# A change to a kernel

A Trainium2 kernel in Tile for eight cores. Each change is traced through the code before it is run; then its result is given, and at the end why.

## The reference

~~~python
import jax, jax.numpy as jnp
from jax import lax
import numpy as np
D_MODEL = 1024
BATCH = 1
SEQ = 1024
DEPTH = 1
D_PLE = 256
GLA_HEADS = 4
GLA_DK = 64
GLA_DV = 128
GLA_KEY = GLA_HEADS * GLA_DK
GLA_VAL = GLA_HEADS * GLA_DV
GLA_GATE_RANK = 16
GLA_GATE_NORM = 16.0
GLA_CHUNK = 64
POOL_WINDOWS = (2, 4, 8, 16)
POOL_GROUPS = len(POOL_WINDOWS)
POOL_WIDTH = D_MODEL - GLA_VAL
POOL_GC = POOL_WIDTH // POOL_GROUPS
D_MIX = GLA_VAL + POOL_WIDTH
D_IN = 2 * GLA_KEY + 2 * GLA_VAL + GLA_GATE_RANK + POOL_WIDTH
D_FF = ((8 * D_MODEL + 3 * 256 - 1) // (3 * 256)) * 256
EPS = 1e-6
kernel_name = "hybrid_gla_multiscale_pool_block"
def rmsnorm(x, g):
    xf = x.astype(jnp.float32)
    y = xf * lax.rsqrt(jnp.mean(xf * xf, axis=-1, keepdims=True) + EPS)
    return (y * g.astype(jnp.float32)).astype(x.dtype)
def gla_chunked(q, k, v, gk):
    B, T, H, DK = q.shape
    DV = v.shape[-1]
    C = GLA_CHUNK
    N = T // C
    def to_chunks(a):
        return a.astype(jnp.float32).reshape(B, N, C, H, a.shape[-1]).transpose(1, 0, 3, 2, 4)
    qc = to_chunks(q) * (DK ** -0.5)
    kc = to_chunks(k)
    vc = to_chunks(v)
    bc = jnp.cumsum(to_chunks(gk), axis=3)
    mask = jnp.tril(jnp.ones((C, C), dtype=bool))[:, :, None]
    def step(S, inp):
        qi, ki, vi, bi = inp
        diff = bi[:, :, :, None, :] - bi[:, :, None, :, :]
        decay = jnp.exp(jnp.where(mask, diff, -jnp.inf))
        attn = jnp.einsum('bhid,bhjd,bhijd->bhij', qi, ki, decay)
        o = jnp.einsum('bhij,bhjv->bhiv', attn, vi) + \
            jnp.einsum('bhid,bhdv->bhiv', qi * jnp.exp(bi), S)
        b_last = bi[:, :, -1, :]
        S = jnp.exp(b_last)[..., None] * S + jnp.einsum(
            'bhjd,bhjv->bhdv', ki * jnp.exp(b_last[:, :, None, :] - bi), vi)
        return S, o
    S0 = jnp.zeros((B, H, DK, DV), jnp.float32)
    _, o = lax.scan(step, S0, (qc, kc, vc, bc))
    return o.transpose(1, 0, 3, 2, 4).reshape(B, T, H, DV)
def multiscale_pool(u, w_pool, pool_scale):
    B, T, _ = u.shape
    uf = u.astype(jnp.float32).reshape(B, T, POOL_GROUPS, POOL_GC)
    cs = jnp.cumsum(uf, axis=1)
    t = jnp.arange(T)
    outs = []
    for gi, w in enumerate(POOL_WINDOWS):
        c = cs[:, :, gi]
        prev = jnp.pad(c, ((0, 0), (w, 0), (0, 0)))[:, :T]
        cnt = jnp.minimum(t + 1, w).astype(jnp.float32)[None, :, None]
        outs.append((c - prev) / cnt - uf[:, :, gi])
    pooled = jnp.stack(outs, axis=2)
    y = jnp.einsum('btgc,gcd->btgd', pooled, w_pool.astype(jnp.float32))
    y = y.reshape(B, T, POOL_WIDTH) * pool_scale.astype(jnp.float32)
    return y.astype(u.dtype)
def setup_float32(seed: int = 0) -> dict:
    key = jax.random.key(0)
    ks = jax.random.split(key, 20)
    f32 = jnp.float32
    def nrm(k, shape, fan_in):
        return jax.random.normal(k, shape, f32) * (fan_in ** -0.5)
    def gain(k, shape):
        return 1.0 + 0.02 * jax.random.normal(k, shape, f32)
    return {
        "x": jax.random.normal(ks[0], (BATCH, SEQ, D_MODEL), f32),
        "p": jax.random.normal(ks[1], (DEPTH, BATCH, SEQ, D_PLE), f32),
        "ln_mix": gain(ks[2], (DEPTH, D_MODEL)),
        "w_in": nrm(ks[3], (DEPTH, D_MODEL, D_IN), D_MODEL),
        "w_gate_lr": nrm(ks[4], (DEPTH, GLA_GATE_RANK, GLA_KEY), GLA_GATE_RANK),
        "b_gate": 0.1 * jax.random.normal(ks[5], (DEPTH, GLA_KEY), f32),
        "gla_norm": gain(ks[6], (DEPTH, GLA_DV)),
        "w_pool": nrm(ks[7], (DEPTH, POOL_GROUPS, POOL_GC, POOL_GC), POOL_GC),
        "pool_scale": gain(ks[8], (DEPTH, POOL_WIDTH)),
        "w_out": nrm(ks[9], (DEPTH, D_MIX, D_MODEL), D_MIX),
        "ln_ffn": gain(ks[10], (DEPTH, D_MODEL)),
        "w_ffn_gate": nrm(ks[11], (DEPTH, D_MODEL, D_FF), D_MODEL),
        "w_ffn_up": nrm(ks[12], (DEPTH, D_MODEL, D_FF), D_MODEL),
        "w_ffn_down": nrm(ks[13], (DEPTH, D_FF, D_MODEL), D_FF),
        "ln_ple": gain(ks[14], (DEPTH, D_MODEL)),
        "w_ple_gate": nrm(ks[15], (DEPTH, D_MODEL, D_MODEL), D_MODEL),
        "w_ple_proj": nrm(ks[16], (DEPTH, D_PLE, D_MODEL), D_PLE),
        "ln_final": gain(ks[17], (D_MODEL,)),
    }
def reference_float32(x, p, ln_mix, w_in, w_gate_lr, b_gate, gla_norm, w_pool, pool_scale,
              w_out, ln_ffn, w_ffn_gate, w_ffn_up, w_ffn_down, ln_ple, w_ple_gate,
              w_ple_proj, ln_final):
    B, T, _ = x.shape
    splits = np.cumsum([GLA_KEY, GLA_KEY, GLA_VAL, GLA_VAL, GLA_GATE_RANK]).tolist()
    h = x
    for i in range(DEPTH):
        a = rmsnorm(h, ln_mix[i])
        z = a @ w_in[i]
        q, k, v, g_out, g_lr, u = jnp.split(z, splits, axis=-1)
        gk = jax.nn.log_sigmoid((g_lr @ w_gate_lr[i] + b_gate[i]).astype(jnp.float32)) / GLA_GATE_NORM
        o = gla_chunked(q.reshape(B, T, GLA_HEADS, GLA_DK),
                        k.reshape(B, T, GLA_HEADS, GLA_DK),
                        v.reshape(B, T, GLA_HEADS, GLA_DV),
                        gk.reshape(B, T, GLA_HEADS, GLA_DK))
        o = rmsnorm(o, gla_norm[i]).reshape(B, T, GLA_VAL).astype(h.dtype)
        o = o * jax.nn.silu(g_out)
        y_pool = multiscale_pool(u, w_pool[i], pool_scale[i])
        mix = jnp.concatenate([o, y_pool], axis=-1) @ w_out[i]
        h = h + mix
        f = rmsnorm(h, ln_ffn[i])
        h = h + (jax.nn.silu(f @ w_ffn_gate[i]) * (f @ w_ffn_up[i])) @ w_ffn_down[i]
        e = rmsnorm(h, ln_ple[i])
        h = h + jax.nn.sigmoid(e @ w_ple_gate[i]) * (p[i].astype(h.dtype) @ w_ple_proj[i])
    return rmsnorm(h, ln_final)
_drawn_inputs = setup_float32
def setup_float32(seed=0):
    import zlib
    import numpy as np
    out = dict(_drawn_inputs(seed))
    spreads = {}
    factors = {'ln_mix': 3.132,
     'b_gate': 3.434,
     'gla_norm': 66.372,
     'pool_scale': 59.291,
     'ln_ffn': 13.971,
     'ln_ple': 200.0,
     'ln_final': 23.755,
     'w_ple_gate': 24.136,
     'p': 8.0,
     'w_ple_proj': 8.0}
    for name, (base, spread) in spreads.items():
        noise = np.random.default_rng([zlib.crc32(name.encode()), seed]).standard_normal(out[name].shape)
        drawn = base * np.exp(spread * noise) if base else spread * noise
        out[name] = __import__('jax').numpy.asarray(drawn.astype(out[name].dtype))
    for name, factor in factors.items():
        out[name] = (out[name] * factor).astype(out[name].dtype)
    return out
def setup_inputs():
    return {k: jnp.asarray(v).astype(jnp.bfloat16) for k, v in setup_float32(0).items()}
def reference(**inputs):
    out = reference_float32(**{k: v.astype(jnp.float32) for k, v in inputs.items()})
    return jax.tree.map(lambda v: v.astype(jnp.bfloat16), out)
~~~

## The kernel

This version passes the check below. Lines that stand in the diff are not repeated here, as marked.

~~~python
import ml_dtypes
import numpy as np
from concourse import bass, mybir
from concourse.libnrt import (
    PhysicalAddress,
# ... lines 6 to 11 stand in the diff
OP = mybir.AluOpType
AF = mybir.ActivationFunctionType
AX = mybir.AxisListType
SYNC = mybir.DependencyInfo(mybir.DependencyClass.Sync, mybir.DependencyReason.DATA)
ALL = ("core_a", "core_b", "hbm")
EPS = 1e-6
WINDOWS = (2, 4, 8, 16)
def input_shard_spec():
    return {
        "x": (None, ALL, None),
        "p": (None, None, ALL, None),
        "w_ffn_gate": (None, None, "hbm"),
        "w_ffn_up": (None, None, "hbm"),
        "w_ffn_down": (None, "hbm", None),
    }
def _shared_constants():
    t = np.arange(128)
    upto = lambda n: (t[:, None] <= n).astype(np.float32)
    tri = (t[:, None] <= t[None, :]).astype(np.float32)
    ref = np.where(t < 64, 31, 95)
# ... lines 32 to 38 stand in the diff
    for core in range(8):
        for g, w in enumerate(WINDOWS):
            for i in range(128):
                cnt = min(core * 128 + i + 1, w)
                for j in range(i - cnt + 1, i + 1):
                    if j >= 0:
                        out[core, j, g * 128 + i] += 1.0 / cnt
                    else:
                        out[core, (core - 1) * 16 + 16 + j, 512 + g * 128 + i] += 1.0 / cnt
                out[core, i, g * 128 + i] -= 1.0
    return out.astype(ml_dtypes.bfloat16)
def _prefix_tables():
    out = np.zeros((8, 128, 72), np.float32)
    for core in range(8):
        for r in range(8):
            for s in range(8):
                out[core, :, r * 8 + s] = float(r < s < core)
# ... lines 56 to 61 stand in the diff
    V, A, G, T = nc.vector, nc.scalar, nc.gpsimd, nc.tensor
    with (
        tc.sbuf_pool(name="sb", bufs=1) as P,
        tc.psum_pool(name="ps", bufs=1) as PS,
    ):
        def sb(name, shape, dt=BF, tag=None):
            return P.tile(shape, dt, name=name, tag=tag or name)
        def mm(name="mm"):
            return PS.tile([128, 512], F32, name=name, tag="mm", bufs=4)
        def acc(name="acc"):
            return PS.tile([128, 512], F32, name=name, tag="acc", bufs=2)
# ... lines 73 to 95 stand in the diff
            for k in range(0, 8, 8 // ks):
# ... lines 97 to 106 stand in the diff
        load_win(0, 256)
        load_win(1552, 2064, 4)
        ptb = sb("ptb", [128, 1024])
        load(ptb[:], nc.inline_tensor(_pool_tables().reshape(1024, -1), name="pool_tbl")[bass.ds(pid * 128, 128)])
# ... lines 111 to 120 stand in the diff
        wg_d = ins["w_ffn_gate"][0].rearrange("(k p) n -> p k n", p=128)
        wu_d = ins["w_ffn_up"][0].rearrange("(k p) n -> p k n", p=128)
# ... lines 123 to 132 stand in the diff
        load(pt[:], ins["p"][0, 0])
        wpp = sb("wpp", [128, 2, 1024])
        load(wpp[:], ins["w_ple_proj"][0].rearrange("(k p) n -> p k n", p=128))
        wpg = sb("wpg", [128, 8, 1024])
        wpg_d = ins["w_ple_gate"][0].rearrange("(k p) n -> p k n", p=128)
        for k in range(8):
            load(wpg[:, k], wpg_d[:, k])
        lnf = sb("lnf", [128, 1024])
# ... lines 141 to 167 stand in the diff
            shared_outs=[t[:] for t in (blast_all, st_all, ut_all, f_recv, d_recv)],
            sems=5,
        ) as cc:
            s_bl, s_st, s_ut, s_f, s_d = cc.sems
            def to_partner(dst, src, sem):
                for arm in tc.SwitchCoreId([ENG.Pool], n=128):
                    d = arm.pa.phys ^ 1
                    pa = PhysicalAddress.from_phys(d)
                    cc.remote_dma_fused([bass.RemoteDMATransfer(
# ... lines 177 to 193 stand in the diff
            ps = mm("glr_ps")
            for k in range(8):
# ... lines 196 to 201 stand in the diff
            V.scalar_tensor_tensor(lg[:], in0=ps[:, 0:256], scalar=r1[:], in1=bg[:], op0=OP.mult, op1=OP.add)
            la = sb("la", [128, 256], F32)
            A.activation(la[:], lg[:], AF.Abs)
            A.activation(la[:], la[:], AF.Exp, scale=-1.0)
# ... lines 206 to 235 stand in the diff
                T.matmul(sps[b:b + 64, (h // 2) * 128:(h // 2) * 128 + 128], lhsT=khat[:, h * 64:h * 64 + 64],
                         rhs=v[:, h * 128:h * 128 + 128], start=True, stop=True)
            st = sb("st", [128, 256])
# ... lines 239 to 273 stand in the diff
                                blast_all[:, :, j].unsqueeze(1).to_broadcast([128, 8, 8]), op=OP.mult)
            wr = sb("wr", [128, 2, 8], F32)
# ... lines 276 to 302 stand in the diff
                T.matmul(yps[:, gs], lhsT=wpool[:, g], rhs=pT[:, gs], start=True, stop=True)
# ... lines 304 to 369 stand in the diff
                    T.matmul(ps[:], lhsT=act[who][:, j], rhs=wd[:, j, n * 512:n * 512 + 512], start=j == 0, stop=j == 10)
                return ps
            d_send = sb("d_send", [128, 1024])
            for n in range(2):
# ... lines 374 to 435 stand in the diff
~~~

## The check

Each version is built for the chip and then run in the instruction-level simulator with its race detector on. The run must end, and the outputs must be finite and agree with the reference within bounds. A version can fail by a data race, a semaphore race, a deadlock, NaN or inf, wrong values, a read of memory that it has not written, or a refusal by the build. The simulator fills memory that was never written with NaN and refuses most reads of bytes that still belong to an earlier tile. Tile gives a tile its slot at its first write; tiles of one tag take their slots in the order in which the code first writes them, while other ready work may be reordered; a deadlock over slots is found when the kernel is built.

## Change 1, to the kernel above

~~~diff
--- before.py
+++ after.py
@@ -6,6 +6,7 @@
     get_dma_mask_from_physical,
     logical_to_physical_core_id,
 )
+from concourse.masks import make_identity
 BF = mybir.dt.bfloat16
 F32 = mybir.dt.float32
 ENG = mybir.EngineType
@@ -32,7 +33,7 @@
     to_ref = (t[:, None] <= ref[None, :]).astype(np.float32)
     q0 = tri - upto(31)
     q1 = np.where(t[None, :] >= 64, tri - upto(95), 0)
-    parts = [np.eye(128), q0, q1, to_ref - tri, 1 - tri, tri, tri]
+    parts = [q0, q1, to_ref - tri, 1 - tri, tri]
     return np.concatenate(parts, 1).astype(ml_dtypes.bfloat16)
 def _pool_tables():
     out = np.zeros((8, 128, 1024), np.float32)
@@ -56,6 +57,9 @@
             out[core, :, 64 + r] = 0.0 if r < core else -1e6
     return out
 def kernel(tc, ins, outs):
+    with tc.manual_schedule(engines={ENG.PE, ENG.Activation, ENG.DVE, ENG.Pool, ENG.SP}):
+        _body(tc, ins, outs)
+def _body(tc, ins, outs):
     nc = tc.nc
     out = outs[0]
     pid = nc.sync.partition_id()
@@ -73,23 +77,29 @@
         def tr(name="tr"):
             return PS.tile([128, 1024], BF, name=name, tag="tr", bufs=2)
         queue = []
-        def load(dst, src, depth=4):
-            i = nc.sync.dma_start(out=dst, in_=src)
-            if len(queue) >= depth:
-                tc.add_manual_dep(i.ins, queue[-depth].name, SYNC, reason="few loads in flight")
-            queue.append(i.ins)
+        def load(dst, src, eng=None, in_flight=1000000):
+            i = (eng or nc.sync).dma_start(out=dst, in_=src)
+            size = 2 * int(np.prod(dst.shape))
+            total = size
+            for old, old_size in reversed(queue):
+                if total + old_size > in_flight:
+                    tc.add_manual_dep(i.ins, old.name, SYNC, reason="few loads in flight")
+                    break
+                total += old_size
+            if eng is None:
+                queue.append((i.ins, size))
+        A.preload_act_table_set("natural_log_exp_and_others")
         xt = sb("xt", [128, 1024])
         load(xt[:], ins["x"][0])
-        con = sb("con", [128, 7 * 128])
-        load(con[:], nc.inline_tensor(_shared_constants(), name="con_tbl")[:])
-        ident, mQ0, mQ1, mK, mS, mI, amask = (con[:, i * 128:(i + 1) * 128] for i in range(7))
         gains = sb("gains", [32, 128])
         V.memset(gains[:], 0.0)
-        load(gains[0:8, :], ins["ln_mix"][0].rearrange("(k p) -> k p", p=128))
-        load(gains[8:16, :], ins["ln_ffn"][0].rearrange("(k p) -> k p", p=128))
-        load(gains[16:24, :], ins["ln_ple"][0].rearrange("(k p) -> k p", p=128))
-        load(gains[24:28, :], ins["pool_scale"][0].rearrange("(k p) -> k p", p=128))
-        load(gains[28:29, :], ins["gla_norm"][0].rearrange("(k p) -> k p", p=128))
+        warm = sb("warm", [128, 512])
+        V.memset(warm[:], 0.0)
+        for name, r0, r1_ in (("ln_mix", 0, 8), ("ln_ffn", 8, 16), ("ln_ple", 16, 24), ("pool_scale", 24, 28), ("gla_norm", 28, 29)):
+            load(gains[r0:r1_, :], ins[name][0].rearrange("(k p) -> k p", p=128), eng=nc.scalar)
+        ident = sb("ident", [128, 128])
+        make_identity(nc, ident[:])
+        ident = ident[:]
         win = sb("win", [128, 8, 2064], tag="bytes_a")
         win_d = ins["w_in"][0].rearrange("(k p) n -> p k n", p=128)
         def load_win(c0, c1, ks=2):
@@ -97,10 +107,14 @@
                 load(win[:, k:k + 8 // ks, c0:c1], win_d[:, k:k + 8 // ks, c0:c1])
         wgl = sb("wgl", [16, 256])
         bg = sb("bg", [128, 256])
+        con = sb("con", [128, 5 * 128])
         load_win(1536, 1552, 1)
         load(wgl[:], ins["w_gate_lr"][0])
         load(bg[:], ins["b_gate"][0].partition_broadcast(128))
         load_win(256, 512)
+        load(con[:], nc.inline_tensor(_shared_constants(), name="con_tbl")[:])
+        mQ0, mQ1, mK, mS, mI = (con[:, i * 128:(i + 1) * 128] for i in range(5))
+        amask = mI
         load_win(512, 1024, 4)
         pre = sb("pre", [128, 72], F32)
         load(pre[:], nc.inline_tensor(_prefix_tables().reshape(1024, -1), name="pre_tbl")[bass.ds(pid * 128, 128)])
@@ -111,10 +125,11 @@
         load_win(1024, 1536, 4)
         wpool = sb("wpool", [128, 4, 128])
         load(wpool[:], ins["w_pool"][0].rearrange("g c d -> c g d"))
-        wout = sb("wout", [128, 8, 1024], tag="bytes_b")
+        wout = [sb("wout%d" % k, [128, 1024], tag="bytes_b%d" % k) for k in range(8)]
         wout_d = ins["w_out"][0].rearrange("(k p) n -> p k n", p=128)
-        for k in (4, 5, 6, 7, 0, 1, 2, 3):
-            load(wout[:, k], wout_d[:, k])
+        KO = (4, 5, 6, 7, 0, 1, 2, 3)
+        for k in KO:
+            load(wout[k][:], wout_d[:, k])
         wg = sb("wg", [128, 8, 1408])
         wu = sb("wu", [128, 8, 1408])
         wd = sb("wd", [128, 11, 1024], tag="bytes_a")
@@ -123,10 +138,9 @@
         wd_d = ins["w_ffn_down"][0].rearrange("(k p) n -> p k n", p=128)
         for b in range(6):
             c0, c1 = b * 256, min(1408, b * 256 + 256)
-            for h in range(2):
-                load(wg[:, 4 * h:4 * h + 4, c0:c1], wg_d[:, 4 * h:4 * h + 4, c0:c1])
-            for h in range(2):
-                load(wu[:, 4 * h:4 * h + 4, c0:c1], wu_d[:, 4 * h:4 * h + 4, c0:c1])
+            for w, w_d in ((wg, wg_d), (wu, wu_d)):
+                for h in range(2):
+                    load(w[:, 4 * h:4 * h + 4, c0:c1], w_d[:, 4 * h:4 * h + 4, c0:c1])
         for k in range(11):
             load(wd[:, k], wd_d[:, k])
         pt = sb("pt", [128, 256])
@@ -141,27 +155,25 @@
         load(lnf[:], ins["ln_final"][:].partition_broadcast(128))
         nhalf = sb("nhalf", [128, 8], F32)
         G.memset(nhalf[:], -0.5)
-        def rstd(ss, n, name, cols=1):
+        def rstd(ms, ms2, name, cols=1):
             r = sb(name, [128, cols], F32)
-            G.tensor_scalar(r[:], ss, 1.0 / n, EPS, op0=OP.mult, op1=OP.add)
+            G.tensor_scalar(r[:], ms, EPS if ms2 is None else ms2, None if ms2 is None else EPS, op0=OP.add,
+                            op1=OP.bypass if ms2 is None else OP.add)
             G.tensor_tensor(r[:], r[:], nhalf[:, 0:cols], op=OP.pow)
             return r
-        def transposed(src, gain, name):
-            ps = tr()
-            for k in range(8):
+        def transposes(ps, src, n, k0=0):
+            for k in range(k0, k0 + n):
                 T.transpose(ps[:, k * 128:(k + 1) * 128], src[:, k * 128:(k + 1) * 128], ident)
-            dst = sb(name, [128, 8, 128])
-            for h in range(2):
-                V.tensor_tensor(
-                    dst[:, 4 * h:4 * h + 4, :],
-                    ps[:, h * 512:h * 512 + 512].rearrange("p (k t) -> p k t", k=4),
-                    gain[:, 4 * h:4 * h + 4].unsqueeze(2).to_broadcast([128, 4, 128]),
-                    op=OP.mult)
-            return dst
+        def evacuate(dst, ps, gain):
+            V.tensor_tensor(
+                dst[:, 0:4, :], ps[:, 0:512].rearrange("p (k t) -> p k t", k=4),
+                gain[:, 0:4].unsqueeze(2).to_broadcast([128, 4, 128]), op=OP.mult)
+            for k in range(4, 8):
+                A.activation(dst[:, k], ps[:, k * 128:k * 128 + 128], AF.Copy, scale=gain[:, k:k + 1])
         blast_all = sb("blast_all", [128, 8, 2], F32)
         st_all = sb("st_all", [128, 8, 256])
         ut_all = sb("ut_all", [128, 512])
-        f_recv = sb("f_recv", [128, 8, 128])
+        f_recv = sb("f_recv", [128, 1026])
         d_recv = sb("d_recv", [128, 1024])
         with tc.collective(
             replica_groups=[list(range(8))],
@@ -177,17 +189,23 @@
                         dma_engine_mask=get_dma_mask_from_physical(arm.pa.phys, d), srcs=[src],
                         dsts=[bass.Dst(dst, rid=pa.rid, pnc=pa.pnc, write_sem=sem.sem)])])
                 cc.wait_inc(sem, 16, acquire=[dst])
+            wps = mm("wps")
+            for i in range(7):
+                T.matmul(wps[:], lhsT=warm[:, 0:128], rhs=warm[:], start=True, stop=True)
             gps = tr("gps")
             T.transpose(gps[:, 0:32], gains[:], ident[0:32, 0:32])
             gn = sb("gn", [128, 32], F32)
             V.tensor_copy(gn[:], gps[:, 0:32])
+            xps = tr("xps")
+            transposes(xps, xt, 8)
+            xT = sb("xT", [128, 8, 128])
+            evacuate(xT, xps, gn[:, 0:8])
             sq = sb("sq", [128, 1024])
             ss1 = sb("ss1", [128, 1], F32)
-            A.activation(sq[:], xt[:], AF.Square, accum_out=ss1[:])
-            r1 = rstd(ss1[:], 1024, "r1")
+            A.activation(sq[:], xt[:], AF.Square, scale=1.0 / 32, accum_out=ss1[:])
+            r1 = rstd(ss1[:], None, "r1")
             r1q = sb("r1q", [128, 1], F32)
             G.tensor_scalar(r1q[:], r1[:], 0.125, None, op0=OP.mult)
-            xT = transposed(xt, gn[:, 0:8], "xT")
             def project(ps, c0, c1):
                 for k in range(8):
                     T.matmul(ps, lhsT=xT[:, k], rhs=win[:, k, c0:c1], start=k == 0, stop=k == 7)
@@ -196,6 +214,8 @@
                 T.matmul(ps[0:16, 0:128], lhsT=win[:, k, 1536:1552], rhs=xT[:, k], start=k == 0, stop=k == 7)
             glr = sb("glr", [16, 128])
             V.tensor_copy(glr[:], ps[0:16, 0:128])
+            kps = acc("kps")
+            project(kps[:, 0:256], 256, 512)
             ps = mm("lg_ps")
             T.matmul(ps[:, 0:256], lhsT=glr[:], rhs=wgl[:], start=True, stop=True)
             lg = sb("lg", [128, 256], F32)
@@ -206,30 +226,37 @@
             A.activation(la[:], la[:], AF.Ln, bias=1.0)
             gk = sb("gk", [128, 256])
             V.scalar_tensor_tensor(gk[:], in0=lg[:], scalar=0.0, in1=la[:], op0=OP.min, op1=OP.subtract)
+            ones = sb("ones", [128, 1])
+            V.memset(ones[:], 1.0)
             cks = mm("cks")
             T.matmul(cks[:, 0:256], lhsT=mS, rhs=gk[:], start=True, stop=True)
             T.matmul(cks[:, 256:512], lhsT=mK, rhs=gk[:], start=True, stop=True)
-            eks = sb("eks", [128, 512], F32)
-            A.activation(eks[:], cks[:], AF.Exp, scale=1.0 / 16)
-            ones = sb("ones", [128, 1])
-            V.memset(ones[:], 1.0)
             bps = mm("bps")
             for j in range(2):
                 T.matmul(bps[:, j:j + 1], lhsT=gk[:, j * 128:(j + 1) * 128], rhs=ones[:], start=True, stop=True)
+            cq = mm("cq")
+            T.matmul(cq[:, 0:256], lhsT=mQ0, rhs=gk[:], start=True, stop=True)
+            T.matmul(cq[:, 256:512], lhsT=mQ1, rhs=gk[:], start=True, stop=True)
+            ci = mm("ci")
+            T.matmul(ci[:, 0:256], lhsT=mI, rhs=gk[:], start=True, stop=True)
+            eks = sb("eks", [128, 512], F32)
+            A.activation(eks[:], cks[:], AF.Exp, scale=1.0 / 16)
             blast = sb("blast", [128, 2], F32)
             V.tensor_copy(blast[:], bps[:, 0:2])
             inc = cc.remote_dma_broadcast_einops(blast_all[:], blast[:], remote_sem=s_bl, repeat="R p f -> S p R f")
             cc.wait_inc(s_bl, inc, acquire=[blast_all[:]])
-            kps = mm("kps")
-            project(kps[:, 0:256], 256, 512)
             khat = sb("khat", [128, 256])
             V.scalar_tensor_tensor(khat[:], in0=kps[:, 0:256], scalar=r1[:], in1=eks[:, 0:256], op0=OP.mult, op1=OP.mult)
             ktil = sb("ktil", [128, 256])
             V.scalar_tensor_tensor(ktil[:], in0=kps[:, 0:256], scalar=r1[:], in1=eks[:, 256:512], op0=OP.mult, op1=OP.mult)
-            vps = mm("vps")
+            eq = sb("eq", [128, 768], F32)
+            A.activation(eq[:, 0:512], cq[:], AF.Exp, scale=1.0 / 16)
+            A.activation(eq[:, 512:768], ci[:, 0:256], AF.Exp, scale=1.0 / 16)
+            vps = acc("vps")
             project(vps[:], 512, 1024)
             v = sb("v", [128, 512])
-            A.activation(v[:], vps[:], AF.Copy, scale=r1[:])
+            A.activation(v[:, 0:256], vps[:, 0:256], AF.Copy, scale=r1[:])
+            V.tensor_scalar(v[:, 256:512], vps[:, 256:512], r1[:], None, op0=OP.mult)
             sps = mm("sps")
             for h in range(4):
                 b = (h % 2) * 64
@@ -239,35 +266,18 @@
             V.tensor_copy(st[:], sps[:, 0:256])
             inc = cc.remote_dma_broadcast_einops(st_all[:], st[:], remote_sem=s_st, repeat="R p f -> S p R f")
             cc.wait_inc(s_st, inc, acquire=[st_all[:]])
-            cq = mm("cq")
-            T.matmul(cq[:, 0:256], lhsT=mQ0, rhs=gk[:], start=True, stop=True)
-            T.matmul(cq[:, 256:512], lhsT=mQ1, rhs=gk[:], start=True, stop=True)
-            eq = sb("eq", [128, 768], F32)
-            A.activation(eq[:, 0:512], cq[:], AF.Exp, scale=1.0 / 16)
-            ci = mm("ci")
-            T.matmul(ci[:, 0:256], lhsT=mI, rhs=gk[:], start=True, stop=True)
-            A.activation(eq[:, 512:768], ci[:, 0:256], AF.Exp, scale=1.0 / 16)
-            qps = mm("qps")
+            qps = acc("qps")
             project(qps[:, 0:256], 0, 256)
             q3 = sb("q3", [128, 3, 256])
-            for n in range(3):
+            for n in (2, 0, 1):
                 V.scalar_tensor_tensor(q3[:, n], in0=qps[:, 0:256], scalar=r1q[:], in1=eq[:, n * 256:n * 256 + 256],
                                        op0=OP.mult, op1=OP.mult)
             qk = tr("qk")
-            for n, src in enumerate((ktil[:, 0:128], ktil[:, 128:256], *(q3[:, n, j * 128:j * 128 + 128] for n in range(3) for j in range(2)))):
+            for n, src in enumerate((ktil[:, 0:128], ktil[:, 128:256], *(q3[:, n, j * 128:j * 128 + 128] for n in (2, 0, 1) for j in range(2)))):
                 T.transpose(qk[:, n * 128:n * 128 + 128], src, ident)
             qkT = sb("qkT", [128, 8, 128])
             V.tensor_copy(qkT[:, 0:4], qk[:, 0:512].rearrange("p (n t) -> p n t", n=4))
             A.copy(qkT[:, 4:8], qk[:, 512:1024].rearrange("p (n t) -> p n t", n=4))
-            at = sb("at", [128, 4, 128])
-            for par in range(2):
-                aps = mm("aps")
-                b = par * 64
-                for j in range(2):
-                    T.matmul(aps[0:64, j * 128:j * 128 + 128], lhsT=qkT[b:b + 64, j, 0:64], rhs=qkT[b:b + 64, 2 + j, :], start=True, stop=True)
-                    T.matmul(aps[64:128, j * 128:j * 128 + 128], lhsT=qkT[b:b + 64, j, 64:128], rhs=qkT[b:b + 64, 4 + j, :], start=True, stop=True)
-                V.tensor_tensor(at[:, 2 * par:2 * par + 2, :], aps[:, 0:256].rearrange("p (j t) -> p j t", j=2),
-                                amask.unsqueeze(1).to_broadcast([128, 2, 128]), op=OP.mult)
             dsum = sb("dsum", [128, 2, 8, 8], F32)
             for j in range(2):
                 V.tensor_tensor(dsum[:, j], pre[:, 0:64].rearrange("p (r s) -> p r s", r=8),
@@ -276,27 +286,52 @@
             V.tensor_reduce(wr[:], dsum[:], axis=AX.X, op=OP.add)
             V.tensor_tensor(wr[:], wr[:], pre[:, 64:72].unsqueeze(1).to_broadcast([128, 2, 8]), op=OP.add)
             A.activation(wr[:], wr[:], AF.Exp, scale=1.0 / 16)
+            A.preload_act_table_set("silu_and_others")
+            at = sb("at", [128, 4, 128])
+            for par in range(2):
+                aps = mm("aps")
+                b = par * 64
+                for j in range(2):
+                    T.matmul(aps[0:64, j * 128:j * 128 + 128], lhsT=qkT[b:b + 64, j, 0:64], rhs=qkT[b:b + 64, 4 + j, :], start=True, stop=True)
+                    T.matmul(aps[64:128, j * 128:j * 128 + 128], lhsT=qkT[b:b + 64, j, 64:128], rhs=qkT[b:b + 64, 6 + j, :], start=True, stop=True)
+                V.tensor_tensor(at[:, 2 * par:2 * par + 2, :], aps[:, 0:256].rearrange("p (j t) -> p j t", j=2),
+                                amask.unsqueeze(1).to_broadcast([128, 2, 128]), op=OP.mult)
             qw = sb("qw", [128, 2, 8, 128])
             for j in range(2):
                 for r in range(8):
-                    V.tensor_scalar(qw[:, j, r], qkT[:, 6 + j], wr[:, j, r:r + 1], None, op0=OP.mult)
-            ups = mm("ups")
+                    (G if r >= 6 else V).tensor_scalar(qw[:, j, r], qkT[:, 2 + j], wr[:, j, r:r + 1], None, op0=OP.mult)
+            ups = acc("ups")
             project(ups[:], 1552, 2064)
             u = sb("u", [128, 512])
             A.activation(u[:], ups[:], AF.Copy, scale=r1[:])
             inc = cc.remote_dma_broadcast_einops(ut_all[:], u[112:128, :], remote_sem=s_ut, repeat="R p f -> S (R p) f")
             cc.wait_inc(s_ut, inc, acquire=[ut_all[:]])
-            gps2 = mm("gps2")
-            project(gps2[:], 1024, 1536)
-            sg = sb("sg", [128, 512], F32)
-            A.activation(sg[:], gps2[:], AF.Silu, scale=r1[:])
+            opss = []
+            for par in range(2):
+                ops = mm("ops")
+                opss.append(ops)
+                for j in range(2):
+                    h = 2 * j + par
+                    T.matmul(ops[:, j * 128:j * 128 + 128], lhsT=at[:, 2 * par + j, :], rhs=v[:, h * 128:h * 128 + 128], start=True, stop=False)
+                    b = par * 64
+                    for r in range(8):
+                        T.matmul(ops[:, j * 128:j * 128 + 128], lhsT=qw[b:b + 64, j, r], rhs=st_all[b:b + 64, r, j * 128:j * 128 + 128], start=False, stop=r == 7)
+            ssq = sb("ssq", [128, 4], F32)
+            for h in range(4):
+                A.activation(sq[:, h * 128:h * 128 + 128], opss[h % 2][:, (h // 2) * 128:(h // 2) * 128 + 128], AF.Square,
+                             scale=128 ** -0.5, accum_out=ssq[:, h:h + 1])
+            ro = rstd(ssq[:], None, "ro", 4)
             pps = mm("pps")
             for g in range(4):
                 gs = slice(g * 128, g * 128 + 128)
                 T.matmul(pps[:, gs], lhsT=u[:, gs], rhs=ptb[:, gs], start=True, stop=False)
                 T.matmul(pps[:, gs], lhsT=ut_all[:, gs], rhs=ptb[:, 512 + g * 128:640 + g * 128], start=False, stop=True)
             pT = sb("pT", [128, 512])
-            A.copy(pT[:], pps[:])
+            V.tensor_copy(pT[:], pps[:])
+            gps2 = acc("gps2")
+            project(gps2[:], 1024, 1536)
+            sg = sb("sg", [128, 512], F32)
+            A.activation(sg[:], gps2[:], AF.Silu, scale=r1[:])
             yps = mm("yps")
             for g in range(4):
                 gs = slice(g * 128, g * 128 + 128)
@@ -304,66 +339,82 @@
             mixT = sb("mixT", [128, 8, 128])
             V.tensor_tensor(mixT[:, 4:8], yps[:].rearrange("p (g t) -> p g t", g=4),
                             gn[:, 24:28].unsqueeze(2).to_broadcast([128, 4, 128]), op=OP.mult)
-            ssq = sb("ssq", [128, 4], F32)
             og = sb("og", [128, 4, 128])
-            opss = []
-            for par in range(2):
-                ops = mm("ops")
-                opss.append(ops)
-                b = par * 64
-                for j in range(2):
-                    h = 2 * j + par
-                    o = ops[:, j * 128:j * 128 + 128]
-                    T.matmul(o, lhsT=at[:, 2 * par + j, :], rhs=v[:, h * 128:h * 128 + 128], start=True, stop=False)
-                    for r in range(8):
-                        T.matmul(o, lhsT=qw[b:b + 64, j, r], rhs=st_all[b:b + 64, r, j * 128:j * 128 + 128], start=False, stop=r == 7)
-                    A.activation(sq[:, h * 128:h * 128 + 128], o, AF.Square, accum_out=ssq[:, h:h + 1])
-            ro = rstd(ssq[:], 128, "ro", 4)
             for h in range(4):
                 V.scalar_tensor_tensor(og[:, h], in0=opss[h % 2][:, (h // 2) * 128:(h // 2) * 128 + 128], scalar=ro[:, h:h + 1],
                                        in1=sg[:, h * 128:h * 128 + 128], op0=OP.mult, op1=OP.mult)
+            hps = [acc("hps") for n in range(2)]
+            for n in range(2):
+                T.matmul(hps[n][:], lhsT=ident, rhs=xt[:, n * 512:n * 512 + 512], start=True, stop=False)
             ot = tr("ot")
             for h in range(4):
                 T.transpose(ot[:, h * 128:h * 128 + 128], og[:, h], ident)
             V.tensor_scalar(mixT[:, 0:4], ot[:, 0:512].rearrange("p (h t) -> p h t", h=4), gn[:, 28:29], None, op0=OP.mult)
+            for k in KO:
+                for n in range(2):
+                    T.matmul(hps[n][:], lhsT=mixT[:, k], rhs=wout[k][:, n * 512:n * 512 + 512], start=False, stop=k == 3)
+            hb = sb("hb", [128, 1024])
+            V.tensor_copy(hb[:, 0:512], hps[0][:])
+            A.copy(hb[:, 512:1024], hps[1][:])
+            fps = tr("fps")
+            transposes(fps, hb, 8)
+            fT = sb("fT", [128, 1026])
+            fTv = fT[:, 0:1024].rearrange("p (k t) -> p k t", k=8)
+            evacuate(fTv, fps, gn[:, 8:16])
+            ss2 = sb("ss2", [128, 2], F32)
+            for n in range(2):
+                A.activation(sq[:, n * 512:n * 512 + 512], hps[n][:], AF.Square, scale=1.0 / 32, accum_out=ss2[:, n:n + 1])
+            r2 = rstd(ss2[:, 0:1], ss2[:, 1:2], "r2")
             h1 = sb("h1", [128, 1024], F32)
-            ss2 = sb("ss2", [128, 2], F32)
-            for n in range(2):
-                cs = slice(n * 512, n * 512 + 512)
-                ps = acc()
-                for i, k in enumerate((4, 5, 6, 7, 0, 1, 2, 3)):
-                    T.matmul(ps[:], lhsT=mixT[:, k], rhs=wout[:, k, cs], start=i == 0, stop=i == 7)
-                V.tensor_tensor(h1[:, cs], ps[:], xt[:, cs], op=OP.add)
-                A.activation(sq[:, cs], h1[:, cs], AF.Square, accum_out=ss2[:, n:n + 1])
-            ss2s = sb("ss2s", [128, 1], F32)
-            G.tensor_tensor(ss2s[:], ss2[:, 0:1], ss2[:, 1:2], op=OP.add)
-            r2 = rstd(ss2s[:], 1024, "r2")
-            f = sb("f", [128, 1024])
-            A.activation(f[:, 0:512], h1[:, 0:512], AF.Copy, scale=r2[:])
-            V.tensor_scalar(f[:, 512:1024], h1[:, 512:1024], r2[:], None, op0=OP.mult)
-            fT = transposed(f, gn[:, 8:16], "fT")
+            G.tensor_copy(fT[:, 1024:1025], r2[:])
+            G.tensor_tensor(fT[:, 1025:1026], r2[:], fT[:, 1024:1025], op=OP.subtract)
             to_partner(f_recv[:], fT[:], s_f)
+            for n in range(2):
+                V.tensor_copy(h1[:, n * 512:n * 512 + 512], hps[n][:])
+            onesf = sb("onesf", [128, 128], F32)
+            G.memset(onesf[:], 1.0)
+            def factor_row(r, name):
+                dg = sb(name + "_diag", [128, 128], F32)
+                V.tensor_scalar(dg[:], ident, r, None, op0=OP.mult)
+                ps = mm("row_ps")
+                T.matmul(ps[:, 0:128], lhsT=onesf[:], rhs=dg[:], start=True, stop=True)
+                row = sb(name, [128, 128], F32)
+                V.tensor_copy(row[:], ps[:, 0:128])
+                return row
             act = {"own": sb("act_own", [128, 11, 128]), "par": sb("act_par", [128, 11, 128])}
-            fin = {"own": fT, "par": f_recv}
-            def gate_up(who, j):
+            fin = {"own": fTv, "par": f_recv[:, 0:1024].rearrange("p (k t) -> p k t", k=8)}
+            row = {}
+            def gate_up_mm(who, j):
                 ps = mm("gu")
                 js = slice(j * 128, j * 128 + 128)
                 for w, c in ((wg, 0), (wu, 128)):
                     for k in range(8):
                         T.matmul(ps[:, c:c + 128], lhsT=w[:, k, js], rhs=fin[who][:, k], start=k == 0, stop=k == 7)
-                sl = P.tile([128, 128], BF, name="sl", tag="sl", bufs=3)
-                A.activation(sl[:], ps[:, 0:128], AF.Silu)
-                V.tensor_tensor(act[who][:, j], ps[:, 128:256], sl[:], op=OP.mult)
-            for j in range(5):
+                return ps
+            def gate_up_act(who, j, ps):
+                gu = P.tile([128, 2, 128], F32, name="gu_s", tag="gu_s", bufs=3)
+                V.tensor_tensor(gu[:], ps[:, 0:256].rearrange("p (c t) -> p c t", c=2),
+                                row[who][:].unsqueeze(1).to_broadcast([128, 2, 128]), op=OP.mult)
+                sl = P.tile([128, 128], F32, name="sl", tag="sl", bufs=3)
+                A.activation(sl[:], gu[:, 0], AF.Silu)
+                V.tensor_tensor(act[who][:, j], gu[:, 1], sl[:], op=OP.mult)
+            def gate_up(who, j):
+                gate_up_act(who, j, gate_up_mm(who, j))
+            first = [gate_up_mm("own", j) for j in range(3)]
+            row["own"] = factor_row(r2[:], "row_own")
+            for j in range(3):
+                gate_up_act("own", j, first[j])
+            for j in range(3, 5):
                 gate_up("own", j)
+            r2p = sb("r2p", [128, 1], F32)
+            V.tensor_tensor(r2p[:], f_recv[:, 1024:1025], f_recv[:, 1025:1026], op=OP.add)
+            row["par"] = factor_row(r2p[:], "row_par")
             for j in range(5):
                 gate_up("par", j)
             for j in range(5, 11):
+                gate_up("par", j)
                 gate_up("own", j)
-                gate_up("par", j)
-            gat = sb("gat", [128, 8, 1024], tag="bytes_b")
-            for r in range(8):
-                G.memset(gat[:, r], 0.0)
+            gat = [sb("gat%d" % r, [128, 1024], tag="bytes_b%d" % r) for r in range(8)]
             def down(who, n):
                 ps = acc()
                 for j in range(11):
@@ -374,62 +425,65 @@
                 ps = down("par", n)
                 (V.tensor_copy if n else A.copy)(d_send[:, n * 512:n * 512 + 512], ps[:])
             to_partner(d_recv[:], d_send[:], s_d)
+            for r in range(8):
+                V.memset(gat[r][:], 0.0)
+            dps = [down("own", n) for n in range(2)]
+            V.tensor_tensor(h1[:], h1[:], d_recv[:], op=OP.add)
             pp_ps = tr("pp_ps")
-            for k in range(2):
-                T.transpose(pp_ps[:, k * 128:k * 128 + 128], pt[:, k * 128:k * 128 + 128], ident)
+            transposes(pp_ps, pt, 2)
             ptT = sb("ptT", [128, 2, 128])
             V.tensor_copy(ptT[:], pp_ps[:, 0:256].rearrange("p (k t) -> p k t", k=2))
             pph = sb("pph", [128, 1024], F32)
+            h2b = sb("h2b", [128, 1024])
+            for n in range(2):
+                V.tensor_tensor(h2b[:, n * 512:n * 512 + 512], dps[n][:], h1[:, n * 512:n * 512 + 512], op=OP.add)
             for n in range(2):
                 ps = mm("pp")
                 for k in range(2):
                     T.matmul(ps[:], lhsT=ptT[:, k], rhs=wpp[:, k, n * 512:n * 512 + 512], start=k == 0, stop=k == 1)
                 A.activation(pph[:, n * 512:n * 512 + 512], ps[:], AF.Copy, scale=0.5)
+            eps_ = tr("eps")
+            transposes(eps_, h2b, 8)
+            eT = sb("eT", [128, 8, 128])
+            evacuate(eT, eps_, gn[:, 16:24])
             h2 = sb("h2", [128, 1024], F32)
-            h2b = sb("h2b", [128, 1024])
             ss3 = sb("ss3", [128, 2], F32)
-            dps = [down("own", n) for n in range(2)]
-            V.tensor_tensor(h1[:], h1[:], d_recv[:], op=OP.add)
-            for n in range(2):
-                cs = slice(n * 512, n * 512 + 512)
-                V.tensor_tensor(h2[:, cs], dps[n][:], h1[:, cs], op=OP.add)
-                A.copy(h2b[:, cs], h2[:, cs])
-                A.activation(sq[:, cs], h2[:, cs], AF.Square, accum_out=ss3[:, n:n + 1])
-            eT = transposed(h2b, gn[:, 16:24], "eT")
-            ss3s = sb("ss3s", [128, 1], F32)
-            G.tensor_tensor(ss3s[:], ss3[:, 0:1], ss3[:, 1:2], op=OP.add)
-            r3 = rstd(ss3s[:], 1024, "r3")
+            for n in range(2):
+                V.tensor_tensor(h2[:, n * 512:n * 512 + 512], dps[n][:], h1[:, n * 512:n * 512 + 512], op=OP.add)
+                A.activation(sq[:, n * 512:n * 512 + 512], h2[:, n * 512:n * 512 + 512], AF.Square, scale=1.0 / 32, accum_out=ss3[:, n:n + 1])
+            r3 = rstd(ss3[:, 0:1], ss3[:, 1:2], "r3")
             r3h = sb("r3h", [128, 1], F32)
             G.tensor_scalar(r3h[:], r3[:], 0.5, None, op0=OP.mult)
-            base = sb("base", [128, 1024], F32)
-            V.tensor_tensor(base[:], h2[:], pph[:], op=OP.add)
             th = sb("th", [128, 1024], F32)
-            ss4 = sb("ss4", [128, 2], F32)
-            for n in range(2):
-                cs = slice(n * 512, n * 512 + 512)
-                ps = acc()
+            ss4 = sb("ss4", [128, 4], F32)
+            for n in range(4):
+                cs = slice(n * 256, n * 256 + 256)
+                ps = mm("lo")
                 for k in range(8):
-                    T.matmul(ps[:], lhsT=eT[:, k], rhs=wpg[:, k, cs], start=k == 0, stop=k == 7)
-                A.activation(th[:, cs], ps[:], AF.Tanh, scale=r3h[:])
-                V.tensor_tensor(th[:, cs], th[:, cs], pph[:, cs], op=OP.mult)
-                V.tensor_tensor(th[:, cs], th[:, cs], base[:, cs], op=OP.add)
-                A.activation(sq[:, cs], th[:, cs], AF.Square, accum_out=ss4[:, n:n + 1])
-            ss4s = sb("ss4s", [128, 1], F32)
-            G.tensor_tensor(ss4s[:], ss4[:, 0:1], ss4[:, 1:2], op=OP.add)
-            r4 = rstd(ss4s[:], 1024, "r4")
+                    T.matmul(ps[:, 0:256], lhsT=eT[:, k], rhs=wpg[:, k, cs], start=k == 0, stop=k == 7)
+                A.activation(th[:, cs], ps[:, 0:256], AF.Tanh, scale=r3h[:])
+                V.scalar_tensor_tensor(th[:, cs], in0=th[:, cs], scalar=1.0, in1=pph[:, cs], op0=OP.add, op1=OP.mult)
+                V.tensor_tensor(th[:, cs], th[:, cs], h2[:, cs], op=OP.add)
+                A.activation(sq[:, cs], th[:, cs], AF.Square, scale=1.0 / 32, accum_out=ss4[:, n:n + 1])
+                V.tensor_tensor(th[:, cs], th[:, cs], lnf[:, cs], op=OP.mult)
+            ss4a = sb("ss4a", [128, 1], F32)
+            G.tensor_tensor(ss4a[:], ss4[:, 0:1], ss4[:, 1:2], op=OP.add)
+            G.tensor_tensor(ss4a[:], ss4a[:], ss4[:, 2:3], op=OP.add)
+            r4 = rstd(ss4a[:], ss4[:, 3:4], "r4")
             y = sb("y", [128, 1024])
-            for n in range(2):
-                cs = slice(n * 512, n * 512 + 512)
-                V.scalar_tensor_tensor(y[:, cs], in0=th[:, cs], scalar=r4[:], in1=lnf[:, cs], op0=OP.mult, op1=OP.mult)
-        with tc.collective(replica_groups=[list(range(8))], shared_outs=[gat[:]], sems=1, stream="out") as cc:
-            (s_o,) = cc.sems
+            V.tensor_scalar(y[:, 0:640], th[:, 0:640], r4[:], None, op0=OP.mult)
+            A.activation(y[:, 640:1024], th[:, 640:1024], AF.Copy, scale=r4[:])
+        with tc.collective(replica_groups=[list(range(8))], shared_outs=[g[:] for g in gat], sems=8, stream="out") as cc:
             for arm in tc.SwitchCoreId([ENG.Pool], n=256):
+                first_core = arm.logical - arm.logical % 8
+                phys = [logical_to_physical_core_id(first_core + r, arm.node_id_4, trn_type="TRN2") for r in range(8)]
                 r = arm.logical % 8
-                d = logical_to_physical_core_id(arm.logical - r, arm.node_id_4, trn_type="TRN2")
-                pa = PhysicalAddress.from_phys(d)
+                pa = PhysicalAddress.from_phys(phys[0])
                 cc.remote_dma_fused([bass.RemoteDMATransfer(
-                    dma_engine_mask=get_dma_mask_from_physical(arm.pa.phys, d), srcs=[y[:]],
-                    dsts=[bass.Dst(gat[:, r], rid=pa.rid, pnc=pa.pnc, write_sem=s_o.sem)])])
+                    dma_engine_mask=get_dma_mask_from_physical(arm.pa.phys, phys[0]), srcs=[y[:]],
+                    dsts=[bass.Dst(gat[r][:], rid=pa.rid, pnc=pa.pnc, write_sem=cc.sems[r].sem)])])
                 if r == 0:
-                    cc.wait_inc(s_o, 4 * 16 + 4 * 8, acquire=[gat[:]])
-        nc.sync.dma_start(out=out[0].rearrange("(r p) f -> p r f", p=128), in_=gat[:])
+                    for s in range(8):
+                        cc.wait_inc(cc.sems[s], bin(get_dma_mask_from_physical(phys[s], phys[0])).count("1"), acquire=[gat[s][:]])
+        for r in range(8):
+            nc.sync.dma_start(out=out[0, r * 128:r * 128 + 128, :], in_=gat[r][:])
~~~

### Trace

1. The diff in order.
 - Import of `make_identity`; table `con` loses `np.eye` and the second `tri`, going from 7 to 5 blocks.
 - The body runs under `tc.manual_schedule` for five engines.
 - `load` limits bytes in flight; the gains go through `nc.scalar`; `warm` and `ident` are new.
 - `wout` and `gat` become eight tiles each, tags `bytes_b0..7`.
 - `rstd` takes means; `transposed` splits into `transposes` and `evacuate`; `f_recv` has 1026 columns.
 - Attention: PSUM tags move (kps, vps, qps, ups, gps2 to `acc`), q3 order becomes 2,0,1, and two qw blocks of each j go to Pool.
 - The residual goes through PE into `hps`; r2 travels in columns 1024 and 1025; `factor_row` and `gu_s` are new.
 - The tail is split in four; the gather uses eight semaphores.

2. Constants. `parts = [q0, q1, to_ref - tri, 1 - tri, tri]` matches `mQ0, mQ1, mK, mS, mI`. The old amask was the second `tri`, and `amask = mI` is the same array. `ident` is written before its first transpose. No index is off.

3. Loads. `queue.append((i.ins, size))` and the loop over `old, old_size` agree, and the dependency points only at an earlier SP load. Could SP block on something loaded later? `wd` shares `bytes_a` with `win`, so its first load waits for the last read of win, `project(gps2...)`. What that needs (xt, gains, win, con, wgl, bg, pre, ptb) is issued before wd. There is no cycle.

4. Slots in first-write order, `mm` with 4. wps, glr, lg, cks fill them. bps takes wps; cq takes glr (read by V into `glr`); ci takes lg; sps and aps0 take the slots of bps and cks (read by `blast` and `eks`, each of which needs only its own tile). aps1 takes cq, ops0 ci, ops1 sps. pps takes aps0 and yps aps1, whose readers `at` stand earlier on V. ops0 and ops1 live until `og`. Then gu0, gu1, gu2 take pps, yps and ops0, and `row_ps` takes the ops1 slot. Three gu tiles are held while row_ps is written: 3 + 1 = 4, which is exactly enough. A fourth held tile would have been a cycle, since the acts that free them need the row. From j=3 each act precedes the next write that needs its slot. The last `lo` tiles follow the two `pp` tiles the same way.

5. `acc` with 2. kps, vps; qps takes kps after khat and ktil; ups takes vps after both halves of v; gps2 takes qps after q3; hps0 takes ups after `u`; hps1 takes gps2 after `sg`. hps is freed by the h1 copies, which V meets before any gate act. Both `down("par")` tiles are copied to d_send before `dps`. `tr` with 2: gps, xps, qk, ot, fps, pp_ps, eps_, each predecessor being read earlier. Banks are 4+2+2 = 8.

6. Cross-core order on Pool. Each core sends blast before waiting for it, then st, then the qw blocks (which need wr from blast_all), then ut, ro, r2, f, d. `G.memset(onesf...)` stands behind the wait for the partner's f, so `row_own` waits for the partner. Does the partner need this core's row to send f? Its send needs only fT and r2, so this costs time and closes no cycle.

7. PSUM sharing. `evacuate` lets V and A read one bank, as do the halves of v and the copies of hps. The Trainium skill says even two reads by different engines in one bank and quadrant collide. Both readers name the same tile, and Tile serializes same-bank pairs of two engines within a tensor. Accumulation: hps starts with `lhsT=ident ... start=True`, then KO with `stop=k == 3`, and 3 is KO's last. Each hps owns a bank. In ops, group j=0 finishes before j=1 starts, so clearing the bank's bits harms nothing open.

8. Indices. qk blocks: 0,1 ktil; 2,3 q3[2]; 4,5 q3[0]; 6,7 q3[1]. aps reads `4 + j` and `6 + j`, qw reads `2 + j`; eq's third part is mI, the whole-prefix factor. All match.

9. Norms. Square with scale 1/32 sums to the mean over 1024, and `128 ** -0.5` gives the mean over 128. `rstd(ss2[:, 0:1], ss2[:, 1:2])` adds the second half and EPS; r4 adds columns 0+1+2, then 3. The gate is (tanh+1)·pph with pph halved, plus h2, which is the sigmoid form. lnf multiplies th after the square has read it, an order Tile tracks.

10. FFN factor. r2 goes as bf16 plus a bf16 remainder, both written by Pool before the send; all 1026 columns arrive and `r2p` adds them in F32. ones·diag(r) gives r[t] on every partition. Both gate and up are multiplied by `row[who]`, which normalises each once. GpSimd touches SBUF only here, and each V op has at most one tensor from PSUM.

11. Gather. Core r writes `gat[r]` with `cc.sems[r]`; core 0 waits for the bit count of the mask from phys[s] to phys[0], the mask the sender uses. The old sum 4·16 + 4·8 = 96 shows that masks of unequal size are expected, and per-sender counting fits. `V.memset(gat[r])` comes after the wout reads and before the collective, so slot and bytes are owned before remote writes.

12. Space per partition, padded to 32 bytes. Up to pre: 39200. ptb, wpool, wout, wg, wu bring 103712. pt, wpp, wpg, lnf: 126752. nhalf and receive buffers: 136096. gn, xT, sq, glr: 140576. lg through qkT: 154400. dsum through sg: 164192. mixT, og, hb, fT, h1: 175488. onesf, diagonals, rows, act, gu_s, sl: 188288. d_send through y: 209280. Sixteen one-column-class tiles: 209792. Against about 208 KiB this leaves about 3,000 bytes. It fits, though any scratch inside `make_identity` is not visible.

13. Weighing. No certain fault was found. The riskiest new access is `row_ps` while three gu tiles are held, closed by `first = [gate_up_mm("own", j) for j in range(3)]` against four slots. Residual doubt lies in SBUF space and in the builder's handling of the fixed order and table preloads. The forecast is that the version passes.

Verdict before the run: it passes the check (chance of passing: 80 in 100).

### Result

The version passed the check.

## Why change 1 passed

A near version produced NaN or inf:

~~~text
concourse.bass_interp.WorkerFailure: Worker process crashed during simulation: 5 (exit code 1), 8 (exit code 1)
Worker 5 raised bass_rust.NonfiniteError: fT_536 has 1 nan elements, 0.0007614522417153996%
(The other workers' errors are in this exception's `raised`, and on stderr.)
~~~

From that version to this one:

~~~diff
--- before.py
+++ after.py
@@ -367,5 +367,6 @@
             r2 = rstd(ss2[:, 0:1], ss2[:, 1:2], "r2")
             h1 = sb("h1", [128, 1024], F32)
-            G.tensor_copy(fT[:, 1024:1026].bitcast(F32), r2[:])
+            G.tensor_copy(fT[:, 1024:1025], r2[:])
+            G.tensor_tensor(fT[:, 1025:1026], r2[:], fT[:, 1024:1025], op=OP.subtract)
             to_partner(f_recv[:], fT[:], s_f)
             for n in range(2):
@@ -406,5 +407,7 @@
             for j in range(3, 5):
                 gate_up("own", j)
-            row["par"] = factor_row(f_recv[:, 1024:1026].bitcast(F32), "row_par")
+            r2p = sb("r2p", [128, 1], F32)
+            V.tensor_tensor(r2p[:], f_recv[:, 1024:1025], f_recv[:, 1025:1026], op=OP.add)
+            row["par"] = factor_row(r2p[:], "row_par")
             for j in range(5):
                 gate_up("par", j)
~~~

The most fragile spot is carrying r2, an F32 factor, inside the BF tile `fT` so that it travels with `to_partner(f_recv[:], fT[:], s_f)`. The near version wrote it as `fT[:, 1024:1026].bitcast(F32)`. The two 16-bit halves of a float then lie in two bf16 elements. The upper half is r2 cut to bf16 and is finite. The lower half holds arbitrary mantissa bits, and a pattern with all eight exponent bits set and a nonzero fraction reads as a bf16 NaN.

The message fits: `fT_536 has 1 nan elements`, and one element in 128 × 1026 = 131328 is 0.00076145 %. The message names no column, but only columns 1024 and 1025 differ between the two versions and the upper half is finite, so the element is a low half. About 254 of 65536 patterns are NaN, so over 128 rows some cores hit one and others do not; the message lists workers 5 and 8.

Here `G.tensor_copy(fT[:, 1024:1025], r2[:])` and the `OP.subtract` line store two real bf16 numbers, the rounded r2 and its remainder. Both are finite when r2 is, and `r2p` adds them into F32. The deciding rule fits the message: when a tile is sent under its own dtype, as `fT[:]` is here, its values are tested in that dtype. On a chip the near version's bits would likely only be copied (not run).

The trace in hindsight. Step 10 came nearest: "r2 goes as bf16 plus a bf16 remainder" describes the lines that keep the tile finite, but it tests precision and order, not NaN patterns; step 13 named `row_ps` as the riskiest access instead.

Step 6 is false in "stands behind the wait for the partner's f, so `row_own` waits for the partner": `cc.wait_inc` by default executes nothing and holds no engine. Later accesses to `f_recv` wait, and `onesf` is not that buffer, so no time is lost there either.

The count 3 + 1 = 4 of step 4 and the 209792 bytes of step 12 recount correctly. The pass settles the doubts over space, the fixed order and the preloads as far as build and simulator go. Steps 2 and 12 touch `make_identity`, whose body is not printed.

To carry over. When a change packs an F32 value into a bf16 tile by `bitcast` and the tile is then sent or read as bf16, check whether the halves, read as bf16, can form NaN patterns. A rounded value plus its remainder stays finite.
